# A change to a kernel

A Trainium2 kernel in raw Bass. Each change is traced through the code before it is run; then its result is given, and at the end why.

## The inputs

From the reference program:

~~~python
D_MODEL = 1024
BATCH = 1
SEQ = 128
DEPTH = 2
DEC_BATCH = 1
DEC_SEQ = 128
PAST_LEN = 128
GRID_W = 64
N_EVEN = (DEPTH + 1) // 2
N_ODD = DEPTH // 2
A_W = D_MODEL // 2
DH_A = 64
H_A = A_W // DH_A
NA_KH = 8
NA_KW = 16
QCB = 16
KCB = 32
NCB = GRID_W // QCB
B_W = D_MODEL // 2
DK = 128
DV = 128
H_B = B_W // DK
CONV_K = 3
CHUNK = 64
MIX_W = A_W + B_W
IN_COLS = 3 * A_W + 4 * B_W + 4 * H_B
POOL_WINDOWS = (2, 4, 8, 16)
POOL_G = D_MODEL // len(POOL_WINDOWS)
D_FF = 7 * D_MODEL // 2
N_EXP = 8
TOP_K = 2
EPS = 1e-6
NEG_INF = -1e30
kernel_name = 'hybrid_diffusion_prefix_step'
_drawn_inputs = setup_inputs
def setup_inputs(seed: int = 0) -> dict:
    key = jax.random.key(seed)
    keys = iter(jax.random.split(key, 40))
    def nrm(shape, scale):
        return jax.random.normal(next(keys), shape, jnp.float32) * scale
    d = D_MODEL
    dt = jnp.exp(jax.random.uniform(next(keys), (N_EVEN, 2, H_B), jnp.float32, math.log(1e-3), math.log(1e-1)))
    a_log = jnp.log(jax.random.uniform(next(keys), (N_EVEN, 2, H_B), jnp.float32, 1.0, 16.0))
    return {
        'x_prompt': nrm((BATCH, SEQ, d), 1.0),
        'x_sample': nrm((DEC_BATCH, DEC_SEQ, d), 1.0),
        'cache_k_ctx': nrm((DEC_BATCH, N_EVEN, PAST_LEN, H_A, DH_A), 1.0),
        'cache_v_ctx': nrm((DEC_BATCH, N_EVEN, PAST_LEN, H_A, DH_A), 1.0),
        'state_delta': nrm((DEC_BATCH, N_EVEN, 2, H_B, DK, DV), 0.1),
        'c': nrm((DEC_BATCH, d), 1.0),
        'c_ctx': nrm((d,), 1.0),
        'w_mod': nrm((DEPTH, d, 6 * d), 0.5 * d ** -0.5),
        'b_mod': nrm((DEPTH, 6 * d), 0.02),
        'norm_g': 1.0 + nrm((DEPTH, 2, d), 0.1),
        'final_g': 1.0 + nrm((d,), 0.1),
        'w_in': nrm((N_EVEN, d, IN_COLS), d ** -0.5),
        'conv_w': nrm((N_EVEN, CONV_K, 3 * B_W), CONV_K ** -0.5),
        'a_log': a_log,
        'dt_bias': dt + jnp.log(-jnp.expm1(-dt)),
        'rpb': nrm((N_EVEN, H_A, 2 * NA_KH - 1, 2 * NA_KW - 1), 0.1),
        'o_gain': 1.0 + nrm((N_EVEN, DV), 0.1),
        'w_out': nrm((N_EVEN, MIX_W, d), MIX_W ** -0.5),
        'ffn_gate': nrm((N_EVEN, d, D_FF), d ** -0.5),
        'ffn_up': nrm((N_EVEN, d, D_FF), d ** -0.5),
        'ffn_down': nrm((N_EVEN, D_FF, d), D_FF ** -0.5),
        'pool_w': nrm((N_ODD, len(POOL_WINDOWS), POOL_G, POOL_G), POOL_G ** -0.5),
        'pool_scale': 1.0 + nrm((N_ODD, d), 0.1),
        'w_router': nrm((N_ODD, d, N_EXP), d ** -0.5),
        'moe_gate': nrm((N_ODD, N_EXP, d, D_FF), d ** -0.5),
        'moe_up': nrm((N_ODD, N_EXP, d, D_FF), d ** -0.5),
        'moe_down': nrm((N_ODD, N_EXP, D_FF, d), D_FF ** -0.5),
    }
def setup_inputs(seed=0):
    import zlib
    import numpy as np
    out = dict(_drawn_inputs(seed))
    spreads = {}
    factors = {'rpb': 32.299, 'o_gain': 3.639, 'cache_k_ctx': 3.035}
    for name, (base, spread) in spreads.items():
        noise = np.random.default_rng([zlib.crc32(name.encode()), seed]).standard_normal(out[name].shape)
        drawn = base * np.exp(spread * noise) if base else spread * noise
        out[name] = __import__('jax').numpy.asarray(drawn.astype(out[name].dtype))
    for name, factor in factors.items():
        out[name] = (out[name] * factor).astype(out[name].dtype)
    return out
~~~

## The kernel

This version passes the check below. Parts that the changes do not touch are left out, as marked.

~~~python
from contextlib import ExitStack
import concourse.bass as bass
from concourse import mybir
F32 = mybir.dt.float32
R32 = mybir.dt.float32r
I32 = mybir.dt.int32
U32 = mybir.dt.uint32
BF16 = mybir.dt.bfloat16
ALU = mybir.AluOpType
ACT = mybir.ActivationFunctionType
AX = mybir.AxisListType
P = 128
D = 1024
KT = D // P
NB = 2
H_A, DH_A, A_W = 8, 64, 512
H_B, DK, B_W = 4, 128, 512
GRID_W = 64
# ... lines 19 to 31 left out
LAST = LEVELS - 2
# ... lines 33 to 44 left out
REGION = 3 * P
# ... lines 46 to 116 left out
def build(nc, x_prompt, x_sample, cache_k, cache_v, state0, c, c_ctx, w_mod, b_mod, norm_g, final_g,
# ... lines 118 to 121 left out
    with top:
# ... lines 123 to 125 left out
        rows_io = nc.dram_tensor("rows_io", (N_EXP * REGION, D), F32, kind="Internal").ap()
        gate_rows = nc.dram_tensor("gate_rows", (4, NB, D), F32, kind="Internal").ap()
        raw_full = [top.enter_context(nc.semaphore(f"raw_full{i}")) for i in range(RAW)]
        ps = top.enter_context(nc.psum_tensor("ps", [P, 8, 512], F32))
# ... lines 130 to 136 left out
        ab = sbuf(top, "ab", [NB, 16])
        alog = sbuf(top, "alog", [8])
        dtb = sbuf(top, "dtb", [8])
# ... lines 140 to 146 left out
        ident = sbuf(top, "ident", [P])
# ... lines 148 to 150 left out
        rowsA, rowsB = vecs[:, 0], vecs[:, 1]
        cstat = flat2(vecs).rearrange("p (k n) -> p k n", n=32)
        cols = sbuf(top, "cols", [92])
        bcol = sbuf(top, "bcol", [2, 48])
        mcol = sbuf(top, "mcol", [2, 48, NB])
        scp = sbuf(top, "scp", [4, KT, NB])
# ... lines 157 to 173 left out
        bias = sbuf(mixer, "bias", [H_A, P])
# ... lines 175 to 179 left out
        w_ab = y[:, 0, 0:P].rearrange("p (k n) -> p k n", n=16)
        sm = sbuf(mixer, "sm", [24, 16])
        ogain = sbuf(mixer, "ogain", [DK])
        front = ExitStack()
        xn0 = sbuf(front, "xn0", [NB, D])
        hTf0 = sbuf(front, "hTf0", [KT, 256])
        hTh0 = sbuf(front, "hTh0", [KT, 256], R32)
        hTl0 = sbuf(front, "hTl0", [KT, 256], R32)
# ... lines 188 to 219 left out
        poolw0 = sbuf(pooling, "poolw0", [KT, POOL_G])
        poolw1 = sbuf(pooling, "poolw1", [KT, POOL_G])
# ... lines 222 to 229 left out
        w_rt = sbuf(tail, "w_rt", [KT, 32])
# ... lines 231 to 269 left out
        def flat(t):
            return t.rearrange("p a b -> p (a b)")
        def load(sp, s0, slot, src):
            sp.wait_ge(s["lo_ready"], s0 - RAW + 1)
            sp.dma_start(raw[:, slot % RAW], src).then_inc(raw_full[slot % RAW], 16)
        def load_unit(sp, unit, src):
            n = AT[unit]
            if n >= RAW:
                kind, i = ORDER[n - RAW]
                sp.wait_ge(s["lo_ready" if kind == "split" else "mod_used"], i + 1)
            dst = raw[:, n % RAW]
            if len(src.shape) == 4:
                dst = dst.rearrange("p (v j) n -> p v j n", v=2)
            sp.dma_start(dst, src).then_inc(raw_full[n % RAW], 16)
        def split_hi(act, i, slot, w, turn):
            act.wait_ge(raw_full[slot % RAW], 16 * turn)
            act.wait_ge(s["weights_used"], i + 1)
            nc.scalar.activation(w_hi[:, w % SPLIT], raw[:, slot % RAW], ACT.Copy).then_inc(s["hi_ready"], 1)
        def split_lo(dve, i, slot, w):
            dve.wait_ge(s["hi_ready"], i + 1)
            nc.vector.tensor_tensor(w_lo[:, w % SPLIT], raw[:, slot % RAW], w_hi[:, w % SPLIT].bitcast(F32),
                                    ALU.subtract).then_inc(s["lo_ready"], 1)
        def unit_hi(act, i):
            n = AT["split", i]
            split_hi(act, i, n, i, n // RAW + 1)
        def unit_lo(dve, i):
            split_lo(dve, i, AT["split", i], i)
# ... lines 297 to 300 left out
        def multiply(pe, i, k, xh, xl, kt0, banks, start, stop, ready=None, done=False):
            pe.wait_ge(s["lo_ready"], i + 1)
            for b, bank in banks:
                cut = slice(b * P, b * P + P)
# ... lines 305 to 318 left out
                    nc.tensor.matmul(ps[:, bank, :], xh[:, kt0 + t, cut], w_hi[:, k % SPLIT, t, :], start=st, stop=False)
                    nc.tensor.matmul(ps[:, bank, :], xl[:, kt0 + t, cut], w_hi[:, k % SPLIT, t, :], start=False, stop=False)
                    last = nc.tensor.matmul(ps[:, bank, :], xh[:, kt0 + t, cut], w_lo[:, k % SPLIT, t, :],
                                            start=False, stop=en)
                if done and b == 0:
                    last.then_inc(s["block_done"], 1)
# ... lines 325 to 344 stand in the diff
                fetch(vc[:, :], cache_v[0, 0].rearrange("t h d -> t (h d)"), "cache_loaded")
            def bias_loads():
                nh, nr, nd = rpb.shape[1:]
                for qr in range(NROW):
                    for kr in range(NROW):
                        src = bass.AP(tensor=rpb.tensor, offset=(nr // 2 + kr - qr) * nd + nd // 2 - (GRID_W - 1),
                                      ap=[[1, GRID_W], [nr * nd, nh], [1, GRID_W]])
                        fetch(bias[qr * GRID_W:(qr + 1) * GRID_W, :, kr * GRID_W:(kr + 1) * GRID_W], src, "bias_loaded")
            def mod_load(i):
                g, kt = i // MOD_KT, i % MOD_KT
                row = w_mod[g // 3].rearrange("(t p) n -> t p n", p=P)[kt]
                if g < 5:
                    first = (0, 2048, 4096, 1024, 3072)[g]
                    load_unit(sp, ("mod", i), row[:, first:first + 2048].rearrange("p (j n) -> p j n", n=512))
                else:
                    load_unit(sp, ("mod", i), row.rearrange("p (v j n) -> p v j n", j=2, n=512)[:, 0:6:5])
            for i in range(MOD_KT):
                mod_load(i)
# ... lines 363 to 370 stand in the diff
                if i == 3:
                    bias_loads()
                for h in range(2):
                    load_unit(sp, ("split", 2 * i + h), rows(w_in[0], 4 * h, ch * 512))
            def wout_load(i):
                load_unit(sp, ("split", WOUT + i), rows(w_out[0], 4 * (i % 2), i // 2 * 512))
# ... lines 377 to 382 left out
            def swiglu(s0, slot0, gate, up, down):
                for k in range(4):
                    load(sp, s0 + k, slot0 + k, rows(gate if k < 2 else up, 4 * (k % 2), 0))
                with sp.Fori(1, NC) as cc:
                    m = s0 + 6 * cc - 2
                    for k in range(6):
                        src = (rows(gate if k < 2 else up, 4 * (k % 2), cc * 512) if k < 4 else
                               down.rearrange("(c t p) n -> c p t n", p=P, t=4)[
                                   cc - 1, :, :, (k - 4) * 512:(k - 3) * 512])
                        load(sp, m + k, slot0 + 4 + k, src)
                for k in range(2):
                    load(sp, s0 + UNITS_E - 2 + k, slot0 + 4 + k,
                         down.rearrange("(c t p) n -> c p t n", p=P, t=4)[NC - 1, :, :, k * 512:(k + 1) * 512])
            sp.wait_ge(s["mod_used"], 5 * MOD_KT)
# ... lines 397 to 399 left out
            def row_load(p, i, e):
                if p == 0 and i == 1:
                    sp.wait_ge(s["rows_sent"], 64)
                sp.wait_ge(s["xg_turned"], N_EXP * p + i)
                n = TOK * POS_G[i]
                src = rows_io.rearrange("(e r) n -> e r n", r=REGION)[e, p * n:p * n + n]
                sp.dma_start(xrow[0:n, :], src).then_inc(s["xrow_loaded"], 16)
            def moe_load(p, n, src):
                k = n % RING
                if p == 0 and n < RING:
                    if k <= 3:
                        sp.wait_ge(s["weights_used"], SPLIT + MOE)
                    elif k <= 6:
                        sp.wait_ge(s["mod_used"], 5 * MOD_KT + 4 + 2 * (k - 4))
                    else:
                        sp.wait_ge(s["mod_cols_turned"], MOD_GROUPS)
                else:
# ... lines 417 to 419 left out
                    if phase in PHASES and u == 3:
                        sp.wait_ge(s["part_done"], PASS_PARTS * q + part_at(i, phase, POS_G[i] - 1) + 1)
                    else:
                        sp.wait_ge(s["weights_used"], counted_base + PASS_COUNTED * q + COUNTED[m])
                a, w = src.shape[1:]
                sp.dma_start(ring[k][:, 0:a * w].rearrange("p (a w) -> p a w", w=w), src).then_inc(ring_full[k], 16)
# ... lines 426 to 435 left out
            def pass_loads(p):
                experts = [0]
                ff_loads(p, 0, "G0", 0)
                for i in range(N_EXP):
# ... lines 440 to 444 left out
                    if i == 0 and p == 0:
                        sp.wait_ge(s["route_ready"], 2)
# ... lines 447 to 457 left out
            with sp.If(passes > 1):
                pass_loads(1)
                pass_loads(2)
            sp.wait_ge(s["y_ready"], 1)
            sp.dma_start(y_prompt[0], xn1[:, 0]).then_inc(s["y_stored"], 16)
            sp.wait_ge(s["y_ready"], 2)
            sp.dma_start(y_sample[0], xn1[:, 1]).then_inc(s["y_stored"], 16)
            sp.wait_ge(s["y_stored"], 32)
            sp.wait_ge(s["kv_stored"], 32)
            sp.wait_ge(s["state_stored"], 16)
        @block.gpsimd
        def _(pool):
# ... lines 470 to 477 left out
            step(nc.gpsimd.memset(ident[:, :], 0.0))
            keep(ident[:, :], [[-1, P]], 0, 1, fill=1.0, op=ALU.not_equal)
# ... lines 480 to 516 left out
            nc.gpsimd.tensor_tensor(z.rearrange("p b (h v) -> p (b h) v", v=DK), z.rearrange("p b (h v) -> p (b h) v", v=DK),
                                    rep(ogain[:, :], 1, 8), ALU.mult).then_inc(s["grep_ready"], 1)
            pool.wait_ge(s["scores_turned"], 2)
            nc.gpsimd.tensor_tensor(ident_d, ident[:, 0:HB], ident[:, HB:P], ALU.add).then_inc(s["attn_masked"], 1)
# ... lines 521 to 549 left out
            def store_gates(n, first, count):
                pool.wait_ge(s["gate_rows_saved"], n)
                cut = slice(2 * (first % 2), 2 * (first % 2) + 2 * count)
                pool.dma_start(gate_rows[first:first + count].rearrange("i b (t p) -> t (i b) p", p=P), grow[0:KT, cut])\
                    .then_inc(s["gate_rows_stored"], 16)
                pool.wait_ge(s["gate_rows_stored"], 16 * n)
            def fetch_gate(i):
                for b in range(NB):
                    pool.dma_start(gate_bc[:, i % 2, b], gate_rows[i, b].partition_broadcast(P))\
# ... lines 559 to 578 left out
            nc.gpsimd.tensor_tensor(band[:, :, :], band[:, :, :], rep(ident[:, :], 1, 4), ALU.subtract).then_inc(s["band_ready"], 1)
# ... lines 580 to 596 left out
            for b, w in ((1, poolw1), (0, poolw0)):
                nc.gpsimd.tensor_tensor(w[:, :, :], poolw0[:, :, :], rep(scp[:, 2, :, b], 2, POOL_G), ALU.mult)\
# ... lines 599 to 628 left out
            for b in range(NB):
                for j in range(4):
                    cut = slice(TOK * j, TOK * j + TOK)
# ... lines 632 to 637 left out
        @block.scalar
        def _(act):
            steps = [0]
            def step(ins):
                steps[0] += 1
                ins.then_inc(s["act_step"], 1)
# ... lines 644 to 649 stand in the diff
                act.wait_ge(s["mod_used"], MOD_KT * (g + 1))
                nc.scalar.activation(mrows[g], ps[:, bank, :], ACT.Copy).then_inc(s["mod_rows_copied"], 1)
            def norm(i):
                xn = xn0 if i == 0 else xn1
                for b in range(NB):
                    if i == 0:
# ... lines 656 to 659 left out
                    nc.scalar.activation(std[:, b:b + 1], sumsq[:, b:b + 1], ACT.Sqrt, scale=1.0 / D, bias=eps[:, 0:1])\
# ... lines 661 to 663 left out
            def modulate(m, i, hTf, hTh=None):
                for b in range(NB):
                    act.wait_ge(s["xn_turned"], 2 * m + b + 1)
                    for t in range(4, KT):
                        last = nc.scalar.activation(hTf[:, t, b * P:b * P + P], ps[:, 4 + 2 * b + t // 4, (t % 4) * P:(t % 4 + 1) * P],
                                                    ACT.Identity, scale=scp[:, i, t, b:b + 1],
                                                    bias=mcol[:, i // 2, 24 * (i % 2) + t, b:b + 1])
                    last.then_inc(s["hT_by_scalar"], 1)
                    if hTh is None:
                        continue
                    act.wait_ge(s["hT_by_scalar"], 2 * m + b + 1)
# ... lines 675 to 684 stand in the diff
                b0 = 4 * (i % 2)
                if kind == "b":
                    out, scale = b_ch[:, 4 * i:4 * i + 4], 1.0
                else:
                    out, scale = {"aq": (qTA, DH_A ** -0.5), "ak": (kTA, 1.0), "av": (vA, 1.0), "z": (z, 1.0)}[kind]
                    out = out[:, :, :]
                src = ps[:, b0:b0 + 2, :]
                if kind not in ("av", "z"):
                    src = src.rearrange("p a (c n) -> p (a c) n", n=256)
                nc.scalar.activation(out, src, ACT.Copy, scale=scale).then_inc(s["proj_saved"], 1)
            def softplus_in():
                act.wait_ge(s["soft_in"], 1)
                act.wait_ge(s["small_loaded"], 64)
                step(nc.scalar.activation(sm[:, 3], sm[:, 1], ACT.Exp, scale=-1.0))
                nc.scalar.activation(sm[:, 5, 0:8], alog[:, :], ACT.Exp)
                nc.scalar.activation(sm[:, 6], ab[:, :, 8:16], ACT.Tanh, scale=0.5)
                nc.scalar.activation(sm[:, 4], sm[:, 3], ACT.Ln, bias=1.0).then_inc(s["softplus_l"], 1)
            def conv_middle(j):
                act.wait_ge(s["proj_saved"], j + 1)
                for t in range(4 * j, 4 * j + 4):
                    nc.scalar.activation(conv_tmp(t), b_ch[:, t], ACT.Identity, scale=conv_cols[:, 1, t:t + 1])\
                        .then_inc(s["conv_mid"], 1)
            def conv_silu(j):
                act.wait_ge(s["conv_sum"], 8 * j + 8)
                nc.scalar.activation(b_ch[:, 4 * j:4 * j + 4], (X[:, 8 * j:8 * j + 8] if j < 2 else XT[:, 0:8])
                                     .rearrange("p (a c) n -> p a (c n)", c=2), ACT.Silu).then_inc(s["conv_done"], 1)
            def decay_exp(b):
# ... lines 712 to 725 stand in the diff
            unit_hi(act, 6)
            copy_proj(2)
            unit_hi(act, 7)
            conv_middle(2)
            act.wait_ge(s["gc_saved"], 1)
            nc.scalar.activation(sm[:, 12], sm[:, 10], ACT.Exp).then_inc(s["egc_ready"], 1)
            nc.scalar.activation(sm[:, 13], sm[:, 11], ACT.Exp).then_inc(s["kdf_ready"], 1)
            unit_hi(act, 8)
            copy_proj(3)
            unit_hi(act, 9)
            decay_exp(0)
            unit_hi(act, 10)
            copy_proj(4)
            unit_hi(act, 11)
# ... lines 740 to 744 left out
            unit_hi(act, 12)
            copy_proj(5)
            unit_hi(act, 13)
            unit_hi(act, 14)
            act.wait_ge(s["k_turned"], 1)
            nc.scalar.activation(kcT[:, :, :], ps[:, 2].rearrange("p (a n) -> p a n", n=P), ACT.Copy).then_inc(s["k_saved"], 1)
            nc.scalar.activation(kc[:, :], ps[:, 3], ACT.Copy).then_inc(s["k_saved"], 1)
            act.wait_ge(s["ss_turned"], 1)
            nc.scalar.activation(sm[:, 16], ps[:, 6, 0:16], ACT.Sqrt, bias=eps[:, 0:1]).then_inc(s["rq_ready"], 1)
            unit_hi(act, 15)
# ... lines 755 to 758 left out
            copy_proj(6)
# ... lines 760 to 768 left out
            for i in range(3):
                act.wait_ge(s["p_turned"], i + 1)
                nc.scalar.activation(PT[i].rearrange("p (a c) n -> p a (c n)", c=4), ps[:, 2 * i:2 * i + 2, :], ACT.Copy)\
                    .then_inc(s["pT_saved"], 1)
            act.wait_ge(s["v_turned"], 1)
            for b in range(NB):
                nc.scalar.activation(flat2(R[:, 8 * b:8 * b + 4]), ps[:, 4 + b], ACT.Copy).then_inc(s["ktok_saved"], 1)
            act.wait_ge(s["ktok_turned"], 1)
            nc.scalar.activation(b_ch[:, 8:10], ps[:, 6].rearrange("p (a n) -> p a n", a=2), ACT.Copy).then_inc(s["ktok_saved"], 1)
            for b in range(NB):
                act.wait_ge(s["L_turned"], b + 1)
                for strip in strips:
                    last = nc.scalar.activation(LTd[strip, 8 * b:8 * b + 8].rearrange("p (a h) n -> p a h n", a=2),
                                                ps[strip, 2 + 2 * b:4 + 2 * b].rearrange("p a (h n) -> p a h n", n=P)[:, :, :, strip],
                                                ACT.Copy)
                last.then_inc(s["LT_saved"], 1)
            for b in range(NB):
                for d in range(2):
                    last = nc.scalar.activation(LO[strips[d], 4 * b:4 * b + 4],
                                                ps[strips[d], 2 + 2 * b + d].rearrange("p (h n) -> p h n", n=P)[:, :, strips[1 - d]],
                                                ACT.Copy)
                last.then_inc(s["LT_saved"], 1)
            def save_m1(l, g):
                act.wait_ge(s["m1_turned"], 4 * l + g + 1)
                part = slice(0, P) if l < LAST else strips[1 - g % 2]
                nc.scalar.activation(flat2(M1d[part, 4 * g:4 * g + 4]), ps[part, g % 2, 0:256], ACT.Copy)\
                    .then_inc(s["m1_saved"], 1)
            def save_xt(l, g):
                act.wait_ge(s["xt_turned"], 4 * (l + 1) + g + 1)
                if l == LAST - 1:
                    near, far = strips[g % 2], strips[1 - g % 2]
                    for part in (near, far):
                        last = nc.scalar.activation(LT[part, 4 * g:4 * g + 4, part],
                                                    ps[part, 2 + g % 2, 0:256].rearrange("p (i n) -> p i n", n=HB), ACT.Copy)
                else:
                    last = nc.scalar.activation(flat2(XTd[:, 4 * g:4 * g + 4]), ps[:, 2 + g % 2, 0:256], ACT.Copy)
                last.then_inc(s["xt_saved"], 1)
            def save_attn(b):
                act.wait_ge(s["attn_turned"], b + 1)
                nc.scalar.activation(attn[:, 8 * b:8 * b + 8].rearrange("p (a c) n -> p a (c n)", c=4), ps[:, 6:8, :], ACT.Copy)\
# ... lines 809 to 812 left out
            for l in range(LAST + 1):
# ... lines 814 to 823 left out
                if l == 0:
                    act.wait_ge(s["ks_turned"], 1)
                    nc.scalar.activation(XT[:, 8:16].rearrange("p (a c) n -> p a (c n)", c=4), ps[:, 6:8, :], ACT.Copy)\
# ... lines 827 to 830 left out
            for g in range(4):
                act.wait_ge(s["vnew_turned"], g + 1)
                nc.scalar.activation(M1[:, 4 * g:4 * g + 4].rearrange("p a n -> p (a n)"), ps[:, g % 2], ACT.Copy)\
# ... lines 834 to 836 left out
            nc.scalar.activation(y[:, 0, 512:1024], ps[:, 4], ACT.Copy).then_inc(s["vnew_saved"], 1)
            act.wait_ge(s["state_turned"], 1)
            nc.scalar.activation(decay[:, 8:16].rearrange("p (a c) n -> p a (c n)", c=4), ps[:, 0:2, :], ACT.Copy)\
# ... lines 840 to 855 left out
            for b in range(NB):
                nc.scalar.activation(hTh1[:, :, b * P:b * P + P], ps[:, 2 * b:2 * b + 2, :].rearrange("p a (c n) -> p (a c) n", n=P),
                                     ACT.Copy).then_inc(s["yT_hi"], 1)
# ... lines 859 to 874 left out
            def ffn_hidden(c):
                for b in range(NB):
                    act.wait_ge(s["h_turned"], NB * c + b + 1)
                    nc.scalar.activation(hcTh[:, :, b * P:b * P + P], ps[:, 2 * b + 1, :].rearrange("p (t n) -> p t n", n=P),
                                         ACT.Copy).then_inc(s["hc_hi"], 1)
# ... lines 880 to 904 left out
            def save_tokens(b):
                act.wait_ge(s["htok_turned"], b + 1)
                nc.scalar.activation(htok[:, b], ps[:, 4 + 2 * b:6 + 2 * b, :], ACT.Copy).then_inc(s["tokens_saved"], 1)
# ... lines 908 to 918 left out
            def save_hidden(p, i, c):
                w = WIDTH[c]
                for g in range(POS_G[i]):
                    at = chunk_at(i, c, g)
                    act.wait_ge(s["h_turned"], hbase + PASS_CHUNKS * p + at + 1)
                    nc.scalar.activation(ffT[c][:, g, 0:w], ps[:, 6 + at % 2, 0:w], ACT.Copy).then_inc(s["hc_hi"], 1)
            def gate_silu(p, i, c):
                w = WIDTH[c]
                for g in range(POS_G[i]):
                    part, at = part_at(i, f"G{c}", g), chunk_at(i, c, g)
# ... lines 929 to 932 left out
                    act.wait_ge(s["part_done"], PASS_PARTS * p + part + 1)
                    nc.scalar.activation(sgm[at % SILUS][:, 0:w], ps[:, part % 4, 0:w], ACT.Silu).then_inc(s["silu_ready"], 1)
            def store_result(p, i, e):
# ... lines 936 to 938 left out
                nc.scalar.activation(yrow[:, 0:w], ps[:, 4:6, :].rearrange("p a n -> p (a n)")[:, 0:w], ACT.Copy)\
# ... lines 940 to 954 left out
            fetch(finalg[:, :], final_g.partition_broadcast(P), "finalg_loaded")
# ... lines 956 to 964 left out
            with act.Fori(0, passes) as p:
# ... lines 966 to 980 left out
                nc.scalar.activation(late_col, ps[:, 0, :].rearrange("p (v n) -> p v n", n=P), ACT.Copy).then_inc(s["late_saved"], 1)
# ... lines 982 to 988 left out
        def _(dve):
# ... lines 990 to 998 left out
            nc.vector.tensor_copy(flat(bcol), ps[:, 6, 128:224]).then_inc(s["cols_saved"], 1)
            step(nc.vector.memset(cstat[:, :, :], 0.0))
            nc.vector.tensor_copy(cstat[:, :, 0:2], csil.rearrange("p (b k) -> p k b", b=NB)).then_inc(s["cols_saved"], 1)
            mcol_all = mcol.rearrange("p l k b -> p (l k) b")
            def save_cols(g, bank):
                dve.wait_ge(s["mod_cols_turned"], g + 1)
                first = (0, 16, 32, 56, 72, None)[g]
                cuts = (((slice(48, 56), slice(0, 2)), (slice(88, 96), slice(2, 4))) if g == 5 else
                        ((slice(first, first + 16), slice(0, 4)),))
                for cut, j in cuts:
                    last = VT(mcol_all[:, cut, :].rearrange("p (j t) b -> p j t b", t=4),
                              ps[:, bank, :].rearrange("p (t j w) -> p j t w", j=4, w=32)[:, j, :, 0:NB],
                              rep(flat(bcol)[:, cut].rearrange("p (j t) -> p j t", t=4), 3, NB), ALU.add)
                last.then_inc(s["mod_cols_saved"], 1)
            def scales(i, saved):
                dve.wait_ge(s["mod_cols_saved"], saved)
                c = 24 * (i % 2) + 8
                step(nc.vector.scalar_tensor_tensor(scp[:, i], mcol[:, i // 2, c:c + 8], 1.0,
                                                    rep(ng_cols[:, i], 2, NB), ALU.add, ALU.mult))
# ... lines 1018 to 1025 left out
            def modulate(m, i, hTf, hTh=None, hTl=None):
                for b in range(NB):
                    dve.wait_ge(s["xn_turned"], 2 * m + b + 1)
                    for t in range(4):
                        last = nc.vector.tensor_scalar(hTf[:, t, b * P:b * P + P], ps[:, 4 + 2 * b, t * P:t * P + P],
                                                       scp[:, i, t, b:b + 1], mcol[:, i // 2, 24 * (i % 2) + t, b:b + 1],
                                                       ALU.mult, ALU.add)
                    last.then_inc(s["hT_by_vector"], 1)
                for b in range(NB if hTh is not None else 0):
                    dve.wait_ge(s["h_hi_ready"], 2 * m + b + 1)
                    VT(hTl[:, :, b * P:b * P + P], hTf[:, :, b * P:b * P + P], hTh[:, :, b * P:b * P + P].bitcast(F32),
                       ALU.subtract).then_inc(s["h_lo_ready"], 1)
            norm(0)
# ... lines 1039 to 1047 stand in the diff
                dve.wait_ge(s["small_loaded"], 64)
                dve.wait_ge(s["cols_saved"], 3)
                step(VT(col(0).rearrange("p (b n) -> p b n", b=NB), ab[:, :, 0:8], rep(dtb[:, :], 1, NB), ALU.add))
                nc.vector.tensor_scalar(col(2), col(0), 0.0, None, ALU.max)
                nc.vector.scalar_tensor_tensor(col(1), col(0), -1.0, col(0), ALU.mult, ALU.max).then_inc(s["soft_in"], 1)
            def gates_out():
                dve.wait_ge(s["softplus_l"], 1)
                dve.wait_ge(s["soft_in"], 1)
                nc.vector.tensor_scalar(col(9), col(6), 0.5, 0.5, ALU.mult, ALU.add).then_inc(s["g_ready"], 1)
                step(VT(col(7), col(2), col(4), ALU.add))
                nc.vector.scalar_tensor_tensor(col(8).rearrange("p (b n) -> p b n", b=NB), col(7).rearrange("p (b n) -> p b n", b=NB),
                                               -1.0, rep(sm[:, 5, 0:8], 1, NB), ALU.mult, ALU.mult).then_inc(s["g_ready"], 1)
            def conv_taps(j):
                for tap in (0, 2):
                    for t in range(4 * j, 4 * j + 4):
# ... lines 1063 to 1066 left out
                        src = b_ch[:, t].rearrange("p (b n) -> p b n", b=NB)
                        dst, src = ((conv_tmp(t)[:, :, 1:P], src[:, :, 0:P - 1]) if tap == 0 else
                                    (conv_tmp(t)[:, :, 0:P - 1], src[:, :, 1:P]))
                        nc.vector.scalar_tensor_tensor(dst, src, conv_cols[:, tap, t:t + 1], dst, ALU.mult, ALU.add)\
                            .then_inc(s["conv_sum"], 1)
            def decay_in(b):
                dve.wait_ge(s["gcrow_turned"], b + 1)
                for d in range(2):
                    cut = slice(8 * b + 4 * d, 8 * b + 4 * d + 4)
                    last = VT(decay[:, cut], ps[:, 6 + d].rearrange("p (h n) -> p h n", n=P),
                              rep(sm[:, 10, cut], 2, P), ALU.subtract)
# ... lines 1078 to 1091 stand in the diff
            VT(col(11), ps[:, 6, 16:32], col(10), ALU.subtract).then_inc(s["gc_saved"], 1)
            conv_taps(1)
            unit_lo(dve, 6)
            unit_lo(dve, 7)
            conv_taps(2)
            decay_in(0)
            unit_lo(dve, 8)
            unit_lo(dve, 9)
            decay_in(1)
            for i in range(10, WOUT + 1):
                unit_lo(dve, i)
# ... lines 1103 to 1105 left out
            VT(XT[:, 8:16], rep(ident[:, :], 1, 8), rep(sm[:, 17, 8:16], 2, P), ALU.mult).then_inc(s["len_diag"], 1)
            unit_lo(dve, WOUT + 1)
# ... lines 1108 to 1123 left out
            for i in range(3):
                VT(PR[i], ps[:, 2 * i:2 * i + 2, :].rearrange("p a (c n) -> p (a c) n", n=P),
                   rep(mx[:, 0 if i == 0 else 3], 2, P), ALU.subtract).then_inc(s["p_in"], 1)
            for i in range(3):
                dve.wait_ge(s["p_exp"], i + 1)
                last = nc.vector.tensor_reduce(den[:, i], PR[i], AX.X, ALU.add)
            step(last)
            step(VT(den[:, 1], den[:, 1], den[:, 2], ALU.add))
# ... lines 1132 to 1135 left out
            for b in range(NB):
                cut = slice(8 * b, 8 * b + 8)
# ... lines 1138 to 1141 left out
            for b in range(NB):
                dve.wait_ge(s["qk_turned"], b + 1)
                for d in range(2):
                    cut = slice(8 * b + 4 * d, 8 * b + 4 * d + 4)
# ... lines 1146 to 1163 left out
            VT(Xd, rep(ident_d, 1, 16), Xd, ALU.subtract).then_inc(s["xx_saved"], 4)
            def update_level(l):
                dve.wait_ge(s["xx_saved"], 4 * l + 4)
                for g in range(4):
                    cut = slice(4 * g, 4 * g + 4)
                    dve.wait_ge(s["xx_turned"], 4 * l + g + 1)
                    out = ps[:, 4 + g % 2, 0:256].rearrange("p (i n) -> p i n", n=HB)
                    if l < LAST:
                        VT(Xd[:, cut], Xd[:, cut], out, ALU.subtract).then_inc(s["xx_saved"], 1)
                    else:
                        part = strips[g % 2]
                        nc.vector.tensor_scalar(LT[part, cut, strips[1 - g % 2]], out[part], -1.0, None, ALU.mult).then_inc(s["xx_saved"], 1)
# ... lines 1176 to 1180 left out
            for b in range(NB):
                for d in range(2):
                    cut = slice(8 * b + 4 * d, 8 * b + 4 * d + 4)
# ... lines 1184 to 1193 left out
            step(VT(R[:, 12:16], R[:, 8:12], ks[:, 4:8], ALU.subtract))
            step(VT(R[:, 8:12], R[:, 8:12], ks[:, 0:4], ALU.subtract))
# ... lines 1196 to 1204 left out
            step(VT(yb1, bank(5), R[:, 0:4], ALU.add))
# ... lines 1206 to 1212 left out
            nc.vector.tensor_scalar(sm[:, 15, 0:8], sm[:, 14, 0:8], 1.0 / DK, EPS, ALU.mult, ALU.add).then_inc(s["yss_ready"], 1)
# ... lines 1214 to 1222 left out
            for b in range(NB):
                dve.wait_ge(s["yT_hi"], b + 1)
                VT(hTl1[:, :, b * P:b * P + P], ps[:, 2 * b:2 * b + 2, :].rearrange("p a (c n) -> p (a c) n", n=P),
                   hTh1[:, :, b * P:b * P + P].bitcast(F32), ALU.subtract).then_inc(s["yT_lo"], 1)
# ... lines 1227 to 1257 left out
            def ffn_hidden_lo(c):
                for b in range(NB):
                    dve.wait_ge(s["hc_hi"], NB * c + b + 1)
                    VT(hcTl[:, :, b * P:b * P + P], ps[:, 2 * b + 1, :].rearrange("p (t n) -> p t n", n=P),
                       hcTh[:, :, b * P:b * P + P].bitcast(F32), ALU.subtract).then_inc(s["hc_lo"], 1)
# ... lines 1263 to 1267 left out
            VT(pgate[:, :, :], mcol[:, 1, 16:24], rep(pscale_cols, 2, NB), ALU.mult).then_inc(s["pgate_ready"], 1)
# ... lines 1269 to 1314 left out
            VT(rt[:, 5, :, 0:1], rt[:, 1, :, 1:2], rt[:, 1, :, 0:1], ALU.subtract).then_inc(s["mask_ready"], 1)
# ... lines 1316 to 1340 left out
            nc.vector.tensor_scalar(npass[:, :], rt[:, 12, 0, 0:1], 2.0, 1.0, ALU.mult, ALU.add).then_inc(s["route_ready"], 1)
            dve.wait_ge(s["route_exp"], 1)
            step(nc.vector.tensor_scalar(rt[:, 5, :, 2:3], rt[:, 5, :, 1:2], 1.0, None, ALU.add))
# ... lines 1344 to 1347 left out
            step(nc.vector.tensor_reduce(rt[:, 13, 1, 0:4], rt[:, 8:10].rearrange("p i b e -> p (i b) e"), AX.X, ALU.add))
            last_start = rt[:, 12, 0, 1:2]
            step(nc.vector.tensor_scalar(last_start, ranked[:, POS_RANK[N_EXP - 1]:POS_RANK[N_EXP - 1] + 1], float(REGION), None, ALU.mult))
            step(nc.vector.scalar_tensor_tensor(last_start, rt[:, 12, 0, 0:1], 2.0 * TOK * POS_G[N_EXP - 1], last_start,
                                                ALU.mult, ALU.add))
# ... lines 1353 to 1360 left out
            VT(apart, at[:, 1], at[:, 0], ALU.subtract)
            step(VT(gate_final, final, rt[:, 5, :, 3:5].rearrange("p b i -> p i b"), ALU.mult))
            VT(gate_kept, rt[:, 5, :, 3:5].rearrange("p b i -> p i b"), gate_final, ALU.subtract)
            VT(gate_late, gate_final[:, 0], gate_final[:, 1], ALU.add)
            step(VT(moved, final, rep(apart, 1, 2), ALU.mult))
            VT(at_kept[:, 0], at[:, 0], moved[:, 0], ALU.add)
            VT(at_kept[:, 1], at[:, 1], moved[:, 1], ALU.subtract)
            step(VT(at_kept[:, 2], at[:, 1], moved[:, 0], ALU.subtract))
            nc.vector.tensor_copy(kept[:, :, :], at_kept).then_inc(s["route_ready"], 1)
            place = rt[:, 14, 0, 4:8].rearrange("p (h b) -> p h b", h=2)
            step(nc.vector.tensor_scalar(place[:, 0], at_kept[:, 2], last_start, None, ALU.subtract))
            step(nc.vector.tensor_scalar(place[:, 1], place[:, 0], float(TOK), float(TOK), ALU.is_ge, ALU.mult))
            step(VT(place[:, 0], place[:, 0], place[:, 1], ALU.add))
            step(nc.vector.tensor_scalar(place[:, 1], place[:, 0], float(TOK), None, ALU.add))
# ... lines 1375 to 1378 left out
            def hidden(p, i, c):
                w = WIDTH[c]
                dve.wait_ge(s["h_turned"], hbase + PASS_CHUNKS * p + chunk_at(i, c, 0))
                for g in range(POS_G[i]):
                    part, at = part_at(i, f"U{c}", g), chunk_at(i, c, g)
                    dve.wait_ge(s["part_done"], PASS_PARTS * p + part + 1)
                    dve.wait_ge(s["silu_ready"], hbase + PASS_CHUNKS * p + at + 1)
                    VT(hm[:, g, 0:w], sgm[at % SILUS][:, 0:w], ps[:, part % 4, 0:w], ALU.mult).then_inc(s["h_ready"], 1)
# ... lines 1387 to 1389 left out
            with dve.Fori(0, passes) as p:
# ... lines 1391 to 1394 left out
                nc.vector.tensor_scalar(rt[:, 11, :, 0:1], rt[:, 11, :, 0:1], float(TOK * POS_G[0]), None, ALU.subtract)\
# ... lines 1396 to 1400 left out
            for b in range(NB):
                acc = picked[b][:, 0]
                step(nc.vector.tensor_scalar(acc, acc, rt[:, 14, 1, b:b + 1], None, ALU.mult))
                step(nc.vector.scalar_tensor_tensor(acc, picked[b][:, 1], rt[:, 14, 1, 2 + b:3 + b], acc, ALU.mult, ALU.add))
                step(VT(acc, acc, gate_bc[:, 1, b], ALU.mult))
                step(VT(x[:, b], x[:, b], acc, ALU.add))
# ... lines 1407 to 1410 left out
            for b in range(NB):
                for h in range(2):
                    half = x[:, b, 512 * h:512 * h + 512]
                    dve.wait_ge(s["y_placed"], 2 * b + h + 1)
                    last = VT(half, half, ps[:, (2 * b + h + 1) % 4, :], ALU.add)
# ... lines 1416 to 1424 left out
        def _(pe):
            MM = nc.tensor.matmul
            def turn(out, src, n=P):
                return nc.tensor.transpose(out, src, ident[0:n, 0:n])
            pe.sem_inc(s["weights_used"], SPLIT)
            pe.wait_ge(s["consts_ready"], 1)
            pe.wait_ge(s["rows_loaded"], 96)
            turn(ps[:, 7, 0:92], rowsA[0:92, :], 92).then_inc(s["rows_turned"], 1)
            turn(ps[:, 6, 128:224], rowsB[0:96, :], 96).then_inc(s["rows_turned"], 1)
            def mod_product(i, bank):
# ... lines 1435 to 1437 left out
                for j in range(4):
                    last = MM(ps[32 * j:32 * j + 32, bank, :], cstat[:, kt, :], raw[:, n % RAW, j, :],
# ... lines 1440 to 1446 left out
            def turn_xn(m, nidx, xn):
                for b in range(NB):
                    pe.wait_ge(s["xn_ready"], 2 * nidx + b + 1)
                    for t in range(KT):
                        last = turn(ps[:, 4 + 2 * b + t // 4, (t % 4) * P:(t % 4 + 1) * P], xn[:, b, t * P:t * P + P])
                    last.then_inc(s["xn_turned"], 1)
            pe.wait_ge(s["cols_saved"], 2)
            for i in range(MOD_KT):
                mod_product(i, 0)
                if i == 5:
# ... lines 1457 to 1470 stand in the diff
                g3 = sm[:, 8].rearrange("p (b d h) -> p b d h", b=NB, d=2)
                o3 = ps[:, 6, 0:16].rearrange("p (b d h) -> p b d h", b=NB, d=2)
                for d in range(2):
                    MM(o3[:, :, d], tri[:, 1 - d], g3[:, :, d], start=True, stop=True)
                MM(ps[:, 6, 16:32], ones[:, :], sm[:, 8], start=True, stop=True).then_inc(s["gc_turned"], 1)
            def spread_rows(b):
# ... lines 1477 to 1483 left out
            def lengths_and_keys():
# ... lines 1485 to 1488 left out
                last.then_inc(s["ss_turned"], 1)
                pe.wait_ge(s["cache_loaded"], 48)
                pe.wait_ge(s["cols_saved"], 3)
                pe.wait_ge(s["proj_saved"], 5)
                for i in range(4):
                    turn(ps[:, 2, i * P:i * P + P], kc[:, i * P:i * P + P])
# ... lines 1495 to 1501 stand in the diff
                if i >= 2:
                    pe.wait_ge(s["proj_saved"], i - 1)
                for h in range(2):
                    n = 2 * i + h
                    if kind in ("av", "z"):
# ... lines 1507 to 1512 stand in the diff
                            kt = 4 * h + t
                            wh = w_hi[:, n % SPLIT, t, q * P:q * P + P]
                            MM(out, wh, hTh0[:, kt, :], start=kt == 0 and q % 2 == 0, stop=False)
                            MM(out, wh, hTl0[:, kt, :], start=False, stop=False)
# ... lines 1517 to 1522 stand in the diff
                    spread_rows(i - 2)
                if i == 5:
                    lengths_and_keys()
            def scores(q_blk, kT, k0, bank0, biased):
                if biased:
                    for par in range(2):
                        MM(ps[:, bank0 + par, :], rev[:, :], bias.rearrange("p (a r) n -> p r a n", r=2)[:, par], start=True, stop=False)
                for a in range(4):
                    for par in range(2):
                        rowsl = slice(64 * par, 64 * par + 64)
# ... lines 1533 to 1570 left out
            for b in range(NB):
                for h in range(H_A):
                    at = 4 * (h % 2) + h // 2
                    cut = slice(h * DH_A, h * DH_A + DH_A)
# ... lines 1575 to 1627 left out
            def xt(l, g):
# ... lines 1629 to 1631 left out
                for i in range(4 * g, 4 * g + 4):
                    for strip in strips:
                        last = MM(block(2, g, i, strip), Xd[strip, i], ident[strip, strip], start=True, stop=True)
# ... lines 1635 to 1794 left out
            pe.wait_ge(s["hT_by_vector"], 6)
            pe.wait_ge(s["hT_by_scalar"], 6)
# ... lines 1797 to 1840 left out
            def product(p, i, phase, between=None):
                w, q = WIDTH[int(phase[1])], i % 2
                for kt in range(KT):
# ... lines 1844 to 1847 left out
                    for g in range(POS_G[i]):
                        part = part_at(i, phase, g)
# ... lines 1850 to 1953 left out
~~~

## The check

Each version is built for the chip and then run in the instruction-level simulator with its race detector on. The run must end, and the outputs must be finite and agree with the reference within bounds. A version can fail by a data race, a semaphore race, a deadlock, NaN or inf, wrong values, a read of memory that it has not written, or a refusal by the build. The simulator fills memory that was never written with NaN and refuses most reads of bytes that still belong to an earlier tile.

## Change 1, to the kernel above

~~~diff
--- before.py
+++ after.py
@@ -325,20 +325,8 @@
             last.then_inc(s["weights_used"], 1)
         @block.sync
         def _(sp):
-            for part, src in ((rowsA[0:8, :], c_ctx.rearrange("(k p) -> k p", p=P)),
-                              (rowsA[8:16, :], c[0].rearrange("(k p) -> k p", p=P)),
-                              (rowsA[16:48, :], norm_g.rearrange("l w (k p) -> (l w k) p", p=P)),
-                              (rowsA[48:84, :], conv_w[0].rearrange("i (t p) -> (i t) p", p=P)),
-                              (rowsA[84:92, :], pool_scale[0].rearrange("(k p) -> k p", p=P)),
-                              (rowsB[0:96, :], b_mod.rearrange("l (k p) -> (l k) p", p=P))):
-                sp.dma_start(part, src).then_inc(s["rows_loaded"], 16)
             def fetch(dst, src, name):
                 sp.dma_start(dst, src).then_inc(s[name], 16)
-            def small_loads():
-                fetch(w_ab[:, :, :], w_in[0].rearrange("(t p) n -> p t n", p=P)[:, :, 7 * 512:7 * 512 + 16], "small_loaded")
-                fetch(alog[:, :], a_log[0].rearrange("d h -> (d h)").partition_broadcast(P), "small_loaded")
-                fetch(dtb[:, :], dt_bias[0].rearrange("d h -> (d h)").partition_broadcast(P), "small_loaded")
-                fetch(ogain[:, :], o_gain[0].partition_broadcast(P), "small_loaded")
             def cache_loads():
                 fetch(s0[:, :, :, :], state0[0, 0].rearrange("d h k v -> k d h v"), "cache_loaded")
                 fetch(kc[:, :], cache_k[0, 0].rearrange("t h d -> t (h d)"), "cache_loaded")
@@ -363,8 +351,6 @@
                 if i == 1:
                     fetch(x[:, 0], x_prompt[0], "x_loaded")
                     fetch(x[:, 1], x_sample[0], "x_loaded")
-                if i == 5:
-                    small_loads()
             for i, (_, ch) in enumerate(WIN_ORDER):
                 if i == 2:
                     cache_loads()
@@ -644,6 +630,17 @@
                 act.wait_ge(s["act_step"], steps[0])
             def fetch(dst, src, name):
                 act.dma_start(dst, src).then_inc(s[name], 16)
+            for part, src in ((rowsA[0:8, :], c_ctx.rearrange("(k p) -> k p", p=P)),
+                              (rowsA[8:16, :], c[0].rearrange("(k p) -> k p", p=P)),
+                              (rowsA[16:48, :], norm_g.rearrange("l w (k p) -> (l w k) p", p=P)),
+                              (rowsA[48:84, :], conv_w[0].rearrange("i (t p) -> (i t) p", p=P)),
+                              (rowsA[84:92, :], pool_scale[0].rearrange("(k p) -> k p", p=P)),
+                              (rowsB[0:96, :], b_mod.rearrange("l (k p) -> (l k) p", p=P))):
+                act.dma_start(part, src).then_inc(s["rows_loaded"], 16)
+            fetch(w_ab[:, :, :], w_in[0].rearrange("(t p) n -> p t n", p=P)[:, :, 7 * 512:7 * 512 + 16], "small_loaded")
+            fetch(alog[:, :], a_log[0].rearrange("d h -> (d h)").partition_broadcast(P), "small_loaded")
+            fetch(dtb[:, :], dt_bias[0].rearrange("d h -> (d h)").partition_broadcast(P), "small_loaded")
+            fetch(ogain[:, :], o_gain[0].partition_broadcast(P), "small_loaded")
             act.wait_ge(s["rows_turned"], 1)
             nc.scalar.activation(csil[:, :], ps[:, 7, 0:16], ACT.Silu).then_inc(s["csil_ready"], 1)
             def copy_rows(g, bank):
@@ -675,10 +672,22 @@
                     act.wait_ge(s["hT_by_vector"], 2 * m + b + 1)
                     nc.scalar.activation(hTh[:, :, b * P:b * P + P], hTf[:, :, b * P:b * P + P], ACT.Copy)\
                         .then_inc(s["h_hi_ready"], 1)
+            def modulate_half(h):
+                act.wait_ge(s["xn_turned"], 2)
+                for b in range(NB):
+                    for t in (4 * h + 2, 4 * h + 3):
+                        last = nc.scalar.activation(hTf0[:, t, b * P:b * P + P], ps[:, 4 + 2 * b + h, (t % 4) * P:(t % 4 + 1) * P],
+                                                    ACT.Identity, scale=scp[:, 0, t, b:b + 1], bias=mcol[:, 0, t, b:b + 1])
+                last.then_inc(s["hT_by_scalar"], 1)
+                act.wait_ge(s["hT_by_scalar"], h + 1)
+                act.wait_ge(s["hT_by_vector"], h + 1)
+                nc.scalar.activation(hTh0[:, 4 * h:4 * h + 4, :], hTf0[:, 4 * h:4 * h + 4, :], ACT.Copy).then_inc(s["h_hi_ready"], 1)
             norm(0)
             copy_rows(0, 0)
+            unit_hi(act, 0)
             act.wait_ge(s["scp_ready"], 1)
-            modulate(0, 0, hTf0, hTh0)
+            modulate_half(0)
+            modulate_half(1)
             def copy_proj(i):
                 kind, _ = WIN_ORDER[i]
                 act.wait_ge(s["weights_used"], used(2 * i + 1))
@@ -712,14 +721,13 @@
                 act.wait_ge(s["diff_ready"], b + 1)
                 nc.scalar.activation(decay[:, 8 * b:8 * b + 8], decay[:, 8 * b:8 * b + 8], ACT.Exp, scale=-1.0)\
                     .then_inc(s["decay_ready"], 1)
-            unit_hi(act, 0)
             unit_hi(act, 1)
             unit_hi(act, 2)
+            unit_hi(act, 3)
+            copy_proj(0)
+            unit_hi(act, 4)
             softplus_in()
-            copy_proj(0)
-            unit_hi(act, 3)
             conv_middle(0)
-            unit_hi(act, 4)
             copy_proj(1)
             unit_hi(act, 5)
             conv_middle(1)
@@ -1039,9 +1047,22 @@
             save_cols(0, 0)
             scales(0, 1)
             dve.sem_inc(s["scp_ready"], 1)
-            modulate(0, 0, hTf0, hTh0, hTl0)
-            dve.wait_ge(s["ab_turned"], 1)
-            nc.vector.tensor_copy(ab.rearrange("p b n -> p (b n)"), ps[:, 2, 0:32]).then_inc(s["cols_saved"], 1)
+            def modulate_half(h):
+                dve.wait_ge(s["xn_turned"], 2)
+                for b in range(NB):
+                    for t in (4 * h, 4 * h + 1):
+                        last = nc.vector.tensor_scalar(hTf0[:, t, b * P:b * P + P], ps[:, 4 + 2 * b + h, (t % 4) * P:(t % 4 + 1) * P],
+                                                       scp[:, 0, t, b:b + 1], mcol[:, 0, t, b:b + 1], ALU.mult, ALU.add)
+                last.then_inc(s["hT_by_vector"], 1)
+            def low_half(h):
+                dve.wait_ge(s["h_hi_ready"], h + 1)
+                cut = slice(4 * h, 4 * h + 4)
+                VT(hTl0[:, cut, :], hTf0[:, cut, :], hTh0[:, cut, :].bitcast(F32), ALU.subtract).then_inc(s["h_lo_ready"], 1)
+            modulate_half(0)
+            unit_lo(dve, 0)
+            low_half(0)
+            modulate_half(1)
+            low_half(1)
             def col(i):
                 return sm[:, i]
             def gates_in():
@@ -1078,14 +1099,14 @@
                 step(last)
                 nc.vector.tensor_scalar(decay[:, 8 * b:8 * b + 8], decay[:, 8 * b:8 * b + 8], 0.0, None, ALU.max)\
                     .then_inc(s["diff_ready"], 1)
-            unit_lo(dve, 0)
-            unit_lo(dve, 1)
+            for i in range(1, 4):
+                unit_lo(dve, i)
+            dve.wait_ge(s["ab_turned"], 1)
+            nc.vector.tensor_copy(ab.rearrange("p b n -> p (b n)"), ps[:, 2, 0:32]).then_inc(s["cols_saved"], 1)
             gates_in()
-            unit_lo(dve, 2)
+            unit_lo(dve, 4)
             gates_out()
-            unit_lo(dve, 3)
             conv_taps(0)
-            unit_lo(dve, 4)
             unit_lo(dve, 5)
             dve.wait_ge(s["gc_turned"], 1)
             step(nc.vector.tensor_copy(col(10), ps[:, 6, 0:16]))
@@ -1457,14 +1478,14 @@
                     pe.wait_ge(s["cols_saved"], 1)
                     turn_xn(0, 0, xn0)
             turn_cols(0, 0)
-            pe.wait_ge(s["small_loaded"], 64)
-            pe.wait_ge(s["cols_saved"], 1)
-            for b in range(NB):
-                pe.wait_ge(s["hT_by_scalar"], b + 1)
-                pe.wait_ge(s["hT_by_vector"], b + 1)
-                for t in range(KT):
-                    last = MM(ps[:, 2, 16 * b:16 * b + 16], hTf0[:, t, b * P:b * P + P], w_ab[:, t, :], start=t == 0, stop=t == KT - 1)
-            last.then_inc(s["ab_turned"], 1)
+            def mix_gates():
+                pe.wait_ge(s["small_loaded"], 64)
+                pe.wait_ge(s["hT_by_scalar"], 2)
+                pe.wait_ge(s["hT_by_vector"], 2)
+                for b in range(NB):
+                    for t in range(KT):
+                        last = MM(ps[:, 2, 16 * b:16 * b + 16], hTf0[:, t, b * P:b * P + P], w_ab[:, t, :], start=t == 0, stop=t == KT - 1)
+                last.then_inc(s["ab_turned"], 1)
             def cumulate():
                 pe.wait_ge(s["g_ready"], 2)
                 pe.wait_ge(s["consts_ready"], 2)
@@ -1495,7 +1516,8 @@
                 for i in range(4):
                     last = turn(ps[:, 3, i * P:i * P + P], kTA[:, i, 0:P])
                 last.then_inc(s["k_turned"], 1)
-            pe.wait_ge(s["h_lo_ready"], 2)
+            for i in range(8):
+                MM(ps[:, 3, 0:256], ident[:, :], flat(cstat), start=True, stop=True)
             pe.wait_ge(s["mod_cols_saved"], 1)
             for i, (kind, _) in enumerate(WIN_ORDER):
                 b0 = 4 * (i % 2)
@@ -1507,6 +1529,8 @@
                         multiply(pe, n, n, hTh0, hTl0, 4 * h, [(0, b0), (1, b0 + 1)], h == 0, h == 1)
                         continue
                     pe.wait_ge(s["lo_ready"], n + 1)
+                    if i == 0:
+                        pe.wait_ge(s["h_lo_ready"], h + 1)
                     for q in range(4):
                         out = ps[:, b0 + q // 2, (q % 2) * 256:(q % 2 + 1) * 256]
                         for t in range(4):
@@ -1517,6 +1541,8 @@
                             last = MM(out, w_lo[:, n % SPLIT, t, q * P:q * P + P], hTh0[:, kt, :], start=False,
                                       stop=kt == KT - 1 and q % 2 == 1)
                     last.then_inc(s["weights_used"], 1)
+                if i == 0:
+                    mix_gates()
                 if i == 1:
                     cumulate()
                 if i in (2, 3):
~~~

### Trace

1. Hunks in order.
   - SP: six `rows_loaded` DMAs and `small_loads` (w_ab, alog, dtb, ogain) leave the queue.
   - SP: the call at `i == 5` goes.
   - ACT: the same ten DMAs are issued at its start.
   - ACT: `modulate_half(h)` replaces `modulate(0, 0, ...)`. It touches PSUM banks 4+2b+h, hTf0, hTh0 and `hT_by_scalar`, `h_hi_ready`. `unit_hi(act, 0)` moves ahead of it.
   - ACT: units 1 to 4, `copy_proj(0)` and `softplus_in` are reordered.
   - DVE: `modulate_half`, `low_half` and an early `unit_lo(dve, 0)`. The bank 2 copy to `ab` moves later.
   - DVE: units 1 to 4 and the gates are reordered.
   - PE: the gate product becomes `mix_gates()`.
   - PE: eight matmuls into `ps[:, 3, 0:256]` replace `wait_ge(h_lo_ready, 2)`.
   - PE: `h_lo_ready >= h + 1` inside projection 0, then `mix_gates()` after it.

2. Moved DMAs. Does any count change? `rows_loaded` still gets 6 × 16 = 96 and PE waits 96. `small_loaded` gets 4 × 16 = 64, and PE, DVE and ACT wait 64. Both are full totals, so partial DMA increments cannot satisfy them early. ACT defines `fetch` before its first use, and the Trainium skill's DMA page lists ACT as a hardware descriptor issuer, so plain copies are legal there. `w_ab` lies over `y[:, 0, 0:P]`. Whether another early user touches y lies in omitted lines, though the old load at `i == 5` had no printed wait on such a user either. No fault is shown.

3. Half semaphores. ACT's trips h=0,1 give `hT_by_scalar` 1, 2 and `h_hi_ready` 1, 2. DVE gives `hT_by_vector` 1, 2 and `h_lo_ready` 1, 2. The old m=0 totals were also 2 each, so a later `2 * m + b + 1` keeps its base.
   - Do the halves cover all tiles? h=0: DVE t=0,1 and ACT t=2,3. h=1: DVE t=4,5 and ACT t=6,7. Both values of b are covered.
   - hTh0 half h is written after both `hT_by_scalar >= h + 1` and `hT_by_vector >= h + 1`.
   - `low_half(h)` waits for `h_hi_ready >= h + 1`, which also covers DVE's own earlier writes.
   - The data flow through SBUF closes.

4. Do the two new modulators share PSUM banks?
   - Old code: DVE read `ps[:, 4 + 2 * b, ...]`, banks 4 and 6. ACT read `4 + 2 * b + t // 4` with t=4..7, banks 5 and 7. These were disjoint.
   - New DVE, h=0: `ps[:, 4 + 2 * b + h, ...]`, t=0,1: bank 4 columns 0..255, then bank 6 columns 0..255.
   - New ACT, h=0: the same expression, t=2,3: bank 4 columns 256..511, then bank 6 columns 256..511.
   - h=1: both engines read banks 5 and 7, split by columns again.
   - All accesses cover 128 partitions, hence all four quadrants.

5. Does any wait order those reads? Both wait for `xn_turned >= 2`. ACT also waits for `scp_ready >= 1`, which DVE raises by `dve.sem_inc(s["scp_ready"], 1)` before its own first read. ACT's `hT_by_vector >= h + 1` stands after its Identity reads and guards only the hTh0 copy. DVE's `modulate_half` waits for nothing from ACT.
   - At h=0 neither direction is ordered: DVE b=0 on bank 4 and ACT b=0 on bank 4 may run together.
   - `unit_hi(act, 0)` delays ACT by weight arrival, but it is not an edge between the two reads.
   - At h=1, DVE passes `low_half(0)`, hence `h_hi_ready >= 1`, before reading bank 5. ACT issues its half 1 right after that increment, so bank 5 is again unordered both ways.

6. Does read against read matter? The PSUM page of the Trainium skill says ScalarE and VectorE reading one bank and quadrant at once raise the collision error even at disjoint columns, and readers mostly get wrong data. A bank must be guarded by semaphore rather than by address. The columns being different does not close this. The suspicion stands, as far as the check treats two reads as a bank conflict.

7. PE's new bank 3 products. The operands are ident [128,128] and `flat(cstat)`, 8 × 32 = 256 columns, fp32, within one bank. cstat is fully written by memset before `cols_saved` reaches 2, which PE waited for before the mod products. ident is covered by `consts_ready >= 1`. Nothing printed reads bank 3 before `turn(ps[:, 3, ...])` in `lengths_and_keys`, whose transposes rewrite all 512 columns on the same queue. The probes are harmless.

8. Projection 0. `copy_proj(0)` followed by `conv_middle(0)` and its `proj_saved >= 1` fits a "b" block, which takes the non-`multiply` branch holding the new wait. h=0 reads kt 0..3 after `h_lo_ready >= 1`. h=1 reads kt 4..7 after 2. It writes banks 0 and 1. Bank 0's turned columns were read before `mod_cols_saved >= 1`. This closes.
   - `mix_gates` writes bank 2 after both modulators finish. Projection 1 then writes banks 4 and 5, so its writes follow all reads of step 4.

9. Gate order and deadlock. DVE runs `unit_lo` 1, 2, 3, then waits `ab_turned`. PE posts it after units 0 and 1. ACT has issued `unit_hi` 1, 2, 3 before `copy_proj(0)`, and their weight-slot waits need at most units already multiplied.
   - DVE `gates_in` raises `soft_in`. ACT does `unit_hi(act, 4)`, then `softplus_in`. DVE's `unit_lo(dve, 4)` needs only `hi_ready >= 5`, and `gates_out` needs `softplus_l`. PE's `cumulate` waits for `g_ready >= 2` after units 2 and 3.
   - With two, three or four split slots, unit 4 needs at most unit 2, multiplied before `cumulate`. No cycle appears.
   - `lengths_and_keys` still waits for `cols_saved >= 3` before reusing bank 2, and the `ab` copy remains the third increment.

10. Early `unit_hi(act, 0)` waits for its raw slot and `weights_used >= 1`. PE's opening `sem_inc` gives SPLIT. The raw load for split 0 depends on mod units that PE consumes without ACT's half modulation. DVE's `unit_lo(dve, 0)` precedes `low_half(0)`, and its `hi_ready >= 1` was raised by ACT before its half 0. This closes. Overlays of w_hi and w_lo are in omitted declarations.

11. Weighing. Counts, data flow and slot order hold. The fault left is the ACT and DVE pair on banks 4 to 7, unordered in both halves where the old split kept the engines on separate banks. It is met at the first modulation. It is possible rather than certain on each schedule, and depends on read pairs counting as conflicts. The forecast is a PSUM bank conflict between the two modulators.

Verdict before the run: it fails with a data race (chance of passing: 42 in 100).

### Result

The version failed with a data race.

~~~text
PsumBankConflict: PSUM bank conflict (core 0): Activation READ(ps) and the earlier DVE READ(ps) both use PSUM bank 4, partitions 0-31, and nothing orders them: the earlier instruction is DVE instruction #12 and engine Activation is only synchronized with DVE instructions through #10.
Prior Instruction I-4688 : DVE TensorScalarPtr out=[dt.float32@hTf0_set+256:[[2048, 128], [1, 128]]] in=[dt.float32@ps_set+2176:[[4096, 128], [1, 128]], dt.float32@scp_set+2:[[64, 128], [1, 1]], dt.float32@mcol_set+2:[[192, 128], [1, 1]]] op0=AluOpType.mult reverse0=False op1=AluOpType.add reverse1=False apply_transpose=False is_tensor_scalar_addr=False is_scalar_tensor_tensor=False is_tensor_tensor_scan=False negate_second_output=False 
Current Instruction I-3294 : ACT Activation wait:S[xn_turned]>=2 out=[dt.float32@hTf0_set+512:[[2048, 128], [1, 128]]] in=[dt.float32@ps_set+2304:[[4096, 128], [1, 128]], dt.float32@mcol_set+4:[[192, 128], [1, 1]], dt.float32@scp_set+4:[[64, 128], [1, 1]], 0] func=ActivationFunctionType.Identity 
~~~

## Trying a fix

Steps 4 to 6 found this fault: Activation's `ps_set+2304` (t=2, b=0) and DVE #12's `ps_set+2176` (t=1, b=0) both read bank 4, and Activation is ordered only through #10. A repair must separate the engines by bank in both halves; splitting by `b` adds no wait.

~~~diff
--- before.py
+++ after.py
@@ -675,6 +675,6 @@
             def modulate_half(h):
                 act.wait_ge(s["xn_turned"], 2)
-                for b in range(NB):
-                    for t in (4 * h + 2, 4 * h + 3):
+                for b in (1,):
+                    for t in range(4 * h, 4 * h + 4):
                         last = nc.scalar.activation(hTf0[:, t, b * P:b * P + P], ps[:, 4 + 2 * b + h, (t % 4) * P:(t % 4 + 1) * P],
                                                     ACT.Identity, scale=scp[:, 0, t, b:b + 1], bias=mcol[:, 0, t, b:b + 1])
@@ -1050,6 +1050,6 @@
             def modulate_half(h):
                 dve.wait_ge(s["xn_turned"], 2)
-                for b in range(NB):
-                    for t in (4 * h, 4 * h + 1):
+                for b in (0,):
+                    for t in range(4 * h, 4 * h + 4):
                         last = nc.vector.tensor_scalar(hTf0[:, t, b * P:b * P + P], ps[:, 4 + 2 * b + h, (t % 4) * P:(t % 4 + 1) * P],
                                                        scp[:, 0, t, b:b + 1], mcol[:, 0, t, b:b + 1], ALU.mult, ALU.add)
~~~

DVE now reads only banks 4 and 5, and ACT only banks 6 and 7. Each engine still writes four tiles per half, and together they cover every `t` and `b`. All increments and waits keep their counts, and the `hTh0` copy still waits for both engines. No space is added. What remains is a second fault in the moved DMAs, the early weight units or the gate order, parts of which rest on omitted lines. Chance of passing: 84 in 100.

The patched version passed the check.

The run confirms that no unordered pair of the two modulators on banks 4 to 7 is left, and it reported no second fault behind it; the patched version was not run on a chip. The patch cures the fault: DVE reads banks 4 and 5, ACT banks 6 and 7. It adds no wait and gives up nothing of the change, since each engine still handles four tiles per half. The try's "must separate the engines by bank" is too strict: a wait that puts each later read after the earlier one would also remove the fault, at the price of an order between the two engines. No other printed place needs mending.

## Why change 1 failed

The rule is on the Trainium skill's PSUM page: two engines on one bank and quadrant at once collide, reads with reads included, even at disjoint columns, and colliding readers mostly get wrong data. Before the change the engines' reads were kept on separate banks, DVE on 4 and 6 and ACT on 5 and 7, so no wait between them was needed. A chip is harmed whenever the two reads overlap in time (not run).

The trace in hindsight. The forecast was right. Steps 4 to 6 decided it: the bank arithmetic, the missing wait, then the page's rule on two reads. The run settles step 6's doubt, "as far as the check treats two reads as a bank conflict": the check does.

Step 11's "possible rather than certain on each schedule" holds for an overlap on a chip, which depends on timing. It does not hold for the check, which reports the missing order itself; no printed wait orders the pair.

The h=1 pairs on banks 5 and 7, which steps 4 and 5 describe, are not in the message; the patch separates them too. Steps 2 and 10 left overlays to omitted lines, and step 9 reasoned over two to four split slots; the patched version's pass raised no fault there.

To carry over. When work on PSUM is re-split between any two of TensorE, ScalarE and VectorE, list the banks each engine touches and require either disjoint banks (or quadrants) or a wait ahead of the later access. Disjoint columns do not help, and reads count.
